# Final feed-forward output stage: a PSUM pool of its own, and a last row tile accumulated and normalised by column halves

A Trainium2 kernel in Tile, reviewed for correctness before it was run.

## The reference

~~~python
import math
import jax, jax.numpy as jnp
from jax import lax
import numpy as np
D_MODEL = 1024
BATCH = 1
SEQ = 512
DEPTH = 2
GRID_W = 64
CTX_LEN = 256
MIX_W = D_MODEL
DA_HEAD_DIM = 64
DA_W = MIX_W // 2
DA_HEADS = DA_W // (2 * DA_HEAD_DIM)
FN_W = MIX_W - DA_W
FN_GROUPS = 4
FN_GW = FN_W // FN_GROUPS
Q_BLOCK = 128
ROPE_THETA = 10000.0
ROPE_AXIS_DIM = DA_HEAD_DIM // 2
HY_FILTER_EMB = 33
HY_FILTER_HIDDEN = 64
HY_DECAY_TARGET = 1e-2
HY_FAST_DECAY = 0.3
HY_SLOW_DECAY = 1.5
FFN_HIDDEN = ((8 * D_MODEL // 3 + 127) // 128) * 128
N_MOD = 6
LN_EPS = 1e-5
F32 = jnp.float32
kernel_name = 'hybrid_diffattn_fnet_hyena_convffn_dit'
def layer_norm(x, g=None, b=None):
    xf = x.astype(F32)
    mu = jnp.mean(xf, -1, keepdims=True)
    var = jnp.mean(jnp.square(xf - mu), -1, keepdims=True)
    y = (xf - mu) * lax.rsqrt(var + LN_EPS)
    if g is not None:
        y = y * g.astype(F32) + b.astype(F32)
    return y.astype(x.dtype)
def ada_params(cvec, w, b):
    m = jax.nn.silu(cvec) @ w + b
    return jnp.split(m[..., None, :], N_MOD, axis=-1)
def modulate(x, shift, scale):
    return layer_norm(x) * (1 + scale) + shift
def dwconv3(u, w, b):
    up = jnp.pad(u, ((0, 0), (1, 1), (0, 0)))
    return up[:, :-2] * w[0] + up[:, 1:-1] * w[1] + up[:, 2:] * w[2] + b
def axial_rope_angles(rows):
    pos_r = jnp.repeat(jnp.arange(rows, dtype=F32), GRID_W)
    pos_c = jnp.tile(jnp.arange(GRID_W, dtype=F32), rows)
    inv = ROPE_THETA ** (-jnp.arange(0, ROPE_AXIS_DIM, 2, dtype=F32) / ROPE_AXIS_DIM)
    return jnp.concatenate([pos_r[:, None] * inv, pos_c[:, None] * inv], -1)
def _rotate(xs, ang):
    x1, x2 = jnp.split(xs, 2, axis=-1)
    cos = jnp.cos(ang)[None, :, None, :].astype(xs.dtype)
    sin = jnp.sin(ang)[None, :, None, :].astype(xs.dtype)
    return jnp.concatenate([x1 * cos - x2 * sin, x2 * cos + x1 * sin], -1)
def rope_2d(x, ang):
    n = ang.shape[-1] // 2
    xr, xc = jnp.split(x, 2, axis=-1)
    return jnp.concatenate([_rotate(xr, ang[:, :n]), _rotate(xc, ang[:, n:])], -1)
def lambda_init(layer_idx):
    return 0.8 - 0.6 * math.exp(-0.3 * layer_idx)
def _split_qk(t):
    B, L, _ = t.shape
    t = t.reshape(B, L, DA_HEADS, 2, DA_HEAD_DIM)
    return t[..., 0, :], t[..., 1, :]
def diff_attention(q1, q2, k1, k2, v, lam):
    B, Lq, H, d = q1.shape
    nb = Lq // Q_BLOCK
    scale = d ** -0.5
    def to_blocks(q):
        return q.reshape(B, nb, Q_BLOCK, H, d).transpose(1, 0, 2, 3, 4)
    def block(qs):
        a1, a2 = qs
        s1 = jnp.einsum('bqhd,bkhd->bhqk', a1, k1).astype(F32) * scale
        s2 = jnp.einsum('bqhd,bkhd->bhqk', a2, k2).astype(F32) * scale
        p = jax.nn.softmax(s1, axis=-1) - lam * jax.nn.softmax(s2, axis=-1)
        return jnp.einsum('bhqk,bkhe->bqhe', p.astype(v.dtype), v)
    o = lax.map(block, (to_blocks(q1), to_blocks(q2)))
    return o.transpose(1, 0, 2, 3, 4).reshape(B, Lq, H, v.shape[-1])
def head_rmsnorm(o, g, post):
    of = o.astype(F32)
    y = of * lax.rsqrt(jnp.mean(of * of, -1, keepdims=True) + LN_EPS) * g.astype(F32) * post
    return y.astype(o.dtype)
def fourier_mix(f):
    B, L, _ = f.shape
    g = f.astype(F32).reshape(B, L, FN_GROUPS, FN_GW)
    return jnp.fft.fftn(g, axes=(1, 3), norm='ortho').real.reshape(B, L, FN_W).astype(f.dtype)
def diff_fourier_mixer(h_lat, h_ctx, w_in, w_out, lq1, lk1, lq2, lk2, subln_g, lam_init, ang, ctx_out):
    B, L, _ = h_lat.shape
    Lc = h_ctx.shape[1]
    lam = (jnp.exp(jnp.sum(lq1.astype(F32) * lk1.astype(F32)))
           - jnp.exp(jnp.sum(lq2.astype(F32) * lk2.astype(F32))) + lam_init)
    post = 1.0 - lam_init
    kv_c = h_ctx @ w_in[:, DA_W:3 * DA_W]
    k1c, k2c = _split_qk(kv_c[..., :DA_W])
    v_c = kv_c[..., DA_W:].reshape(B, Lc, DA_HEADS, 2 * DA_HEAD_DIM)
    p = h_lat @ w_in
    q, k, v, f = jnp.split(p, [DA_W, 2 * DA_W, 3 * DA_W], axis=-1)
    q1, q2 = _split_qk(q)
    k1, k2 = _split_qk(k)
    q1, q2, k1, k2 = rope_2d(q1, ang), rope_2d(q2, ang), rope_2d(k1, ang), rope_2d(k2, ang)
    v = v.reshape(B, L, DA_HEADS, 2 * DA_HEAD_DIM)
    K1 = jnp.concatenate([k1c, k1], axis=1)
    K2 = jnp.concatenate([k2c, k2], axis=1)
    V = jnp.concatenate([v_c, v], axis=1)
    o = head_rmsnorm(diff_attention(q1, q2, K1, K2, V, lam), subln_g, post).reshape(B, L, DA_W)
    y_lat = jnp.concatenate([o, fourier_mix(f)], axis=-1) @ w_out
    y_ctx = None
    if ctx_out:
        q1c, q2c = _split_qk(h_ctx @ w_in[:, :DA_W])
        oc = head_rmsnorm(diff_attention(q1c, q2c, k1c, k2c, v_c, lam), subln_g, post).reshape(B, Lc, DA_W)
        y_ctx = jnp.concatenate([oc, fourier_mix(h_ctx @ w_in[:, 3 * DA_W:])], axis=-1) @ w_out
    return y_lat, y_ctx
def hyena_filter_freq(L, w1, b1, w2, b2, w3, b3, freq, w4):
    t = jnp.linspace(0.0, 1.0, L, dtype=F32)[:, None]
    bands = (HY_FILTER_EMB - 1) // 2
    w = 2.0 * math.pi * jnp.arange(L, dtype=F32)[:, None] / L
    fb = jnp.linspace(1e-4, bands - 1, bands, dtype=F32)[None, :]
    z = jnp.concatenate([t, jnp.cos(fb * w), -jnp.sin(fb * w)], axis=-1)
    fr = freq.astype(F32)
    hdn = jnp.sin(fr * (z @ w1.astype(F32) + b1.astype(F32)))
    hdn = jnp.sin(fr * (hdn @ w2.astype(F32) + b2.astype(F32)))
    hdn = jnp.sin(fr * (hdn @ w3.astype(F32) + b3.astype(F32)))
    h = (hdn @ w4.astype(F32)).reshape(L, 2, D_MODEL)
    min_decay = math.log(HY_DECAY_TARGET) / HY_SLOW_DECAY
    max_decay = math.log(HY_DECAY_TARGET) / HY_FAST_DECAY
    deltas = jnp.abs(jnp.linspace(min_decay, max_decay, D_MODEL, dtype=F32))
    h = h * jnp.exp(-t * deltas)[:, None, :]
    hf, hb = h[:, 0], h[:, 1]
    k2 = jnp.concatenate([hf, jnp.zeros((1, D_MODEL), F32), hb[1:][::-1]], axis=0)
    k2 = k2 / jnp.sum(jnp.abs(k2), axis=0, keepdims=True)
    return jnp.fft.rfft(k2, axis=0)
def hyena_mixer(h, w_in, conv_w, conv_b, filt, d_skip, w_out):
    L = h.shape[1]
    u = dwconv3(h @ w_in, conv_w, conv_b)
    x0, x1, v = jnp.split(u, 3, axis=-1)
    v = v * x1
    k_f = hyena_filter_freq(L, *filt)
    vf = v.astype(F32)
    y = jnp.fft.irfft(jnp.fft.rfft(vf, n=2 * L, axis=1) * k_f[None], n=2 * L, axis=1)[:, :L]
    y = (y + vf * d_skip.astype(F32)).astype(h.dtype)
    return (y * x0) @ w_out
def conv_ffn(h, w_in, conv_w, conv_b, w_out):
    u = dwconv3(h @ w_in, conv_w, conv_b)
    a, g = jnp.split(u, 2, axis=-1)
    return (jax.nn.gelu(a, approximate=False) * g) @ w_out
def setup_inputs(seed: int = 0) -> dict:
    key = jax.random.key(seed)
    ks = jax.random.split(key, 34)
    n_even = (DEPTH + 1) // 2
    n_odd = DEPTH // 2
    beta = (8 * DEPTH) ** -0.25
    D = D_MODEL
    F = FFN_HIDDEN
    H = HY_FILTER_HIDDEN
    def nrm(k, shape, s):
        return jax.random.normal(k, shape, F32) * s
    return {
        'x': nrm(ks[0], (BATCH, SEQ, D), 1.0),
        'c': nrm(ks[1], (BATCH, D), 1.0),
        'ctx': nrm(ks[2], (BATCH, CTX_LEN, D), 1.0),
        'c_ctx': nrm(ks[3], (D,), 1.0),
        'mod_w': nrm(ks[4], (DEPTH, D, N_MOD * D), D ** -0.5),
        'mod_b': nrm(ks[5], (DEPTH, N_MOD * D), 0.02),
        'ln1_g': 1.0 + nrm(ks[6], (DEPTH, D), 0.02),
        'ln1_b': nrm(ks[7], (DEPTH, D), 0.02),
        'ln2_g': 1.0 + nrm(ks[8], (DEPTH, D), 0.02),
        'ln2_b': nrm(ks[9], (DEPTH, D), 0.02),
        'ffn_w_in': nrm(ks[10], (DEPTH, D, 2 * F), D ** -0.5),
        'ffn_conv_w': nrm(ks[11], (DEPTH, 3, 2 * F), 3 ** -0.5),
        'ffn_conv_b': nrm(ks[12], (DEPTH, 2 * F), 0.02),
        'ffn_w_out': nrm(ks[13], (DEPTH, F, D), beta * F ** -0.5),
        'da_w_in': nrm(ks[14], (n_even, D, 3 * DA_W + FN_W), D ** -0.5),
        'da_w_out': nrm(ks[15], (n_even, MIX_W, D), beta * MIX_W ** -0.5),
        'da_lam_q1': nrm(ks[16], (n_even, DA_HEAD_DIM), 0.1),
        'da_lam_k1': nrm(ks[17], (n_even, DA_HEAD_DIM), 0.1),
        'da_lam_q2': nrm(ks[18], (n_even, DA_HEAD_DIM), 0.1),
        'da_lam_k2': nrm(ks[19], (n_even, DA_HEAD_DIM), 0.1),
        'da_subln_g': 1.0 + nrm(ks[20], (n_even, 2 * DA_HEAD_DIM), 0.02),
        'hy_w_in': nrm(ks[21], (n_odd, D, 3 * MIX_W), D ** -0.5),
        'hy_conv_w': nrm(ks[22], (n_odd, 3, 3 * MIX_W), 3 ** -0.5),
        'hy_conv_b': nrm(ks[23], (n_odd, 3 * MIX_W), 0.02),
        'hy_f_w1': nrm(ks[24], (n_odd, HY_FILTER_EMB, H), HY_FILTER_EMB ** -0.5),
        'hy_f_b1': nrm(ks[25], (n_odd, H), 0.1),
        'hy_f_w2': nrm(ks[26], (n_odd, H, H), H ** -0.5),
        'hy_f_b2': nrm(ks[27], (n_odd, H), 0.1),
        'hy_f_w3': nrm(ks[28], (n_odd, H, H), H ** -0.5),
        'hy_f_b3': nrm(ks[29], (n_odd, H), 0.1),
        'hy_f_freq': 1.0 + nrm(ks[30], (n_odd, H), 0.1),
        'hy_f_w4': nrm(ks[31], (n_odd, H, 2 * MIX_W), H ** -0.5),
        'hy_d': nrm(ks[32], (n_odd, MIX_W), 1.0),
        'hy_w_out': nrm(ks[33], (n_odd, MIX_W, D), beta * MIX_W ** -0.5),
    }
def reference(x, c, ctx, c_ctx, mod_w, mod_b, ln1_g, ln1_b, ln2_g, ln2_b,
              ffn_w_in, ffn_conv_w, ffn_conv_b, ffn_w_out,
              da_w_in, da_w_out, da_lam_q1, da_lam_k1, da_lam_q2, da_lam_k2, da_subln_g,
              hy_w_in, hy_conv_w, hy_conv_b, hy_f_w1, hy_f_b1, hy_f_w2, hy_f_b2,
              hy_f_w3, hy_f_b3, hy_f_freq, hy_f_w4, hy_d, hy_w_out):
    n_lat = x.shape[1]
    rows = n_lat // GRID_W
    ang = axial_rope_angles(rows)
    alpha = (2 * DEPTH) ** 0.25
    for i in range(DEPTH):
        even = i % 2 == 0
        ctx_out = any(j % 2 == 0 for j in range(i + 1, DEPTH))
        sh1, sc1, g1, sh2, sc2, g2 = ada_params(c, mod_w[i], mod_b[i])
        h_lat = modulate(x, sh1, sc1)
        if even or ctx_out:
            csh1, csc1, cg1, csh2, csc2, cg2 = ada_params(c_ctx, mod_w[i], mod_b[i])
            h_ctx = modulate(ctx, csh1, csc1)
        if even:
            e = i // 2
            y_lat, y_ctx = diff_fourier_mixer(h_lat, h_ctx, da_w_in[e], da_w_out[e],
                                              da_lam_q1[e], da_lam_k1[e], da_lam_q2[e], da_lam_k2[e],
                                              da_subln_g[e], lambda_init(i), ang, ctx_out)
        else:
            o = i // 2
            filt = (hy_f_w1[o], hy_f_b1[o], hy_f_w2[o], hy_f_b2[o], hy_f_w3[o], hy_f_b3[o],
                    hy_f_freq[o], hy_f_w4[o])
            y_lat = hyena_mixer(h_lat, hy_w_in[o], hy_conv_w[o], hy_conv_b[o], filt, hy_d[o], hy_w_out[o])
            if ctx_out:
                y_ctx = hyena_mixer(h_ctx, hy_w_in[o], hy_conv_w[o], hy_conv_b[o], filt, hy_d[o], hy_w_out[o])
        ffn = (ffn_w_in[i], ffn_conv_w[i], ffn_conv_b[i], ffn_w_out[i])
        x = layer_norm(alpha * x + g1 * y_lat, ln1_g[i], ln1_b[i])
        x = layer_norm(alpha * x + g2 * conv_ffn(modulate(x, sh2, sc2), *ffn), ln2_g[i], ln2_b[i])
        if ctx_out:
            ctx = layer_norm(alpha * ctx + cg1 * y_ctx, ln1_g[i], ln1_b[i])
            ctx = layer_norm(alpha * ctx + cg2 * conv_ffn(modulate(ctx, csh2, csc2), *ffn), ln2_g[i], ln2_b[i])
    return x
_drawn_inputs = setup_inputs
def setup_inputs(seed=0):
    import zlib
    import numpy as np
    out = dict(_drawn_inputs(seed))
    spreads = {}
    factors = {'ffn_conv_b': 6.882,
     'da_lam_q1': 3.562,
     'da_lam_q2': 4.619,
     'da_lam_k2': 3.627,
     'da_subln_g': 28.643,
     'hy_conv_b': 4.877,
     'hy_f_b1': 4.554,
     'hy_f_freq': 7.137}
    for name, (base, spread) in spreads.items():
        noise = np.random.default_rng([zlib.crc32(name.encode()), seed]).standard_normal(out[name].shape)
        drawn = base * np.exp(spread * noise) if base else spread * noise
        out[name] = __import__('jax').numpy.asarray(drawn.astype(out[name].dtype))
    for name, factor in factors.items():
        out[name] = (out[name] * factor).astype(out[name].dtype)
    return out
~~~

## The kernel before

This version passed the check below.

Parts that the change does not touch are left out, as marked.

~~~python
import math
from contextlib import ExitStack, contextmanager
import numpy as np
import concourse.bass as bass
import concourse.tile as tile
from concourse import mybir
from concourse.masks import make_identity
F32 = mybir.dt.float32
F32R = mybir.dt.float32r
AF = mybir.ActivationFunctionType
ALU = mybir.AluOpType
AX = mybir.AxisListType
PSUM = bass.MemoryType.PSUM
DRAM = bass.MemoryType.DRAM
D = 1024
L = 512
LC = 256
KD = D // 128
FH = 2816
NF = FH // 128
NH = 4
EPS = 1e-5
ALPHA = 4.0**0.25
LAM0 = 0.2
POST = 0.8
TWO_PI = 2.0 * math.pi
MAGIC = 12582912.0
# ... lines 28 to 93 left out
def layouts(I):
    A = {}
# ... lines 96 to 140 left out
class Trunk:
    WB = 4
    NS = 6
    EARLY = 2
    slot = 0
    ATT = "SFLV.SFLVM.VSFLM.SFLVM.SFLVM.SFLVM.SFLVM.SFLVM.SFLVM.LVMS.SFFLVM.SFLVMF.SLVM.SFLVM.SFLVM.SVFLM"
    HY = "GPGSIPSPISPGISGxI"
    def __init__(self, tc, I, out, dbg=None):
        self.tc, self.nc, self.I, self.out, self.dbg = tc, tc.nc, I, out, dbg or {}
    def dump(self, name, ap):
        if name in self.dbg:
            self.nc.sync.dma_start(self.dbg[name], ap)
    def pool(self, name, bufs=1, **kw):
        return self.tc.tile_pool(name=name, bufs=bufs, reuse_waits="tile", **kw)
    def bank(self, tag, bufs, name, n=1):
        shape = [128, 512] if n == 1 else [128, n, 512]
        return self.ps.tile(shape, F32, tag=tag, bufs=bufs, name=name)
    def big(self, name, slot=None):
        if slot is None:
            slot = self.slot % 4
            self.slot += 1
        return self.bank(f"big{slot}", 1, name, 2)
    def h_tiles(self, name):
        return tuple(
            Halves([self.H.tile([128, 4, L], F32R, tag=f"h{x}{i}", name=f"{name}{x}{i}") for i in range(2)])
            for x in "hl"
        )
    def raw(self, src, name):
        t = self.W.tile([128, 2048], F32, tag="raw", bufs=3, name=name)
        self.nc.sync.dma_start(t if len(src.shape) == 2 else t.rearrange("p (k d) -> p k d", k=2), src)
        return t
    def constant(self, pool, src, shape, name, **kw):
        ts = []
        for i in range(2):
            t = pool.tile(shape, F32R, name=f"{name}{i}", **kw)
# ... lines 176 to 189 left out
    def wtile(self, tag, shape, name):
# ... lines 191 to 193 left out
        for pool, bufs in self.rings:
            if n < bufs:
                return pool.tile(shape, F32R, tag=tag, bufs=bufs, name=name)
            n -= bufs
    def wsplit(self, raw, name, take=(None, None)):
# ... lines 199 to 204 left out
        return hs, ls
    def mm3(self, ps, lh, ll, rh, rl, first=True, last=True):
        mm = self.nc.tensor.matmul
        mm(ps, ll, rh, start=first, stop=False, skip_group_check=True)
# ... lines 209 to 219 left out
    def tiny(self, tag, n):
        t = self.sm.tile([128, n], F32, tag=tag, bufs=2, name=tag)
        return [t[:, i : i + 1] for i in range(n)]
    def rstd(self, r, var, eps, scale=1.0):
        nc = self.nc
        nc.scalar.activation(r, var, AF.Sqrt, bias=eps, scale=scale)
        nc.vector.reciprocal(r, r)
    def mod_jobs(self, l, piece):
        nc = self.nc
        acc = self.cst.tile([128, D], F32, tag="acc", name=f"acc{l}{piece}")
# ... lines 230 to 244 left out
        if piece in (2, 5):
            g = self.cst.tile([128, D], F32, tag="gate", name=f"g{l}{piece}")
# ... lines 247 to 252 left out
        else:
# ... lines 254 to 260 left out
            o = MODB0 + (l * 6 + piece) * 8
            nc.vector.tensor_tensor(m, ps[:, 0:16:2], self.pp[:, o : o + 8], op=ALU.add)
            if piece in (1, 4):
                nc.vector.tensor_scalar(m, m, 1.0, None, op0=ALU.add)
            self.mods[l, piece, 0] = m
        yield
        yield
    def mod_queue(self, pieces):
        for l, piece in pieces:
            yield from self.mod_jobs(l, piece)
    def mod_step(self, n=1):
        for _ in range(int(2 * n)):
            next(self.modq, None)
    def mod(self, l, piece):
        while (l, piece, 0) not in self.mods:
            next(self.modq)
        return self.mods[l, piece, 0]
    def mod_tile(self, l, piece, s):
        return self.cst.tile([128, KD], F32, tag=f"mod{piece}{s}", name=f"mod{l}{piece}{s}")
    def ln_rows(self, l, which, scale):
        rows = []
        for i in range(2):
            t = self.rows.tile([128, D], F32, tag=f"row{i}", name=f"ln{l}{which}{i}")
            self.nc.sync.dma_start(t, self.I["ln"][l, 2 * which + i : 2 * which + i + 1].broadcast_to((128, D)))
            if scale != 1.0:
                self.nc.gpsimd.tensor_scalar(t, t, scale, 0.0, op0=ALU.mult, op1=ALU.add)
            rows.append(t)
        return rows
    def run(self):
        nc, tc, I = self.nc, self.tc, self.I
        with ExitStack() as es:
            enter = es.enter_context
            self.cst = enter(tc.tile_pool(name="cst", bufs=1))
            self.sm = enter(tc.tile_pool(name="sm", bufs=1))
            self.W = enter(tc.tile_pool(name="W", bufs=1))
            self.rings, self.turn = [(self.W, self.WB)], {}
            self.H = enter(tc.tile_pool(name="H", bufs=1))
            self.dr = enter(tc.tile_pool(name="dr", bufs=1, space=DRAM))
            self.mods = {}
            self.modq = self.mod_queue([(0, 4), (0, 3)])
            hp = enter_pool(self.pool("hc", side="right"))
            ch = hp.pool.tile([128, KD, LC], F32R, name="ch")
            cl = hp.pool.tile([128, KD, LC], F32R, name="cl")
            mp = enter_pool(self.pool("mT"))
            mT = Cols(mp.pool, [4, 5, 6, 7, 0, 1, 2, 3], "mT")
            with tc.tile_pool(name="ps0", bufs=1, space=PSUM) as self.ps:
                with self.pool("start") as sp:
                    th, tl = self.start(sp)
            with self.pool("ps1", space=PSUM) as self.ps:
                self.spare = lambda name: self.bank("pj", 2, name)
                with self.pool("att") as self.p:
                    fp, rest = self.attention(th, tl, ch, cl, mT, hp)
                fp.close()
            wp = enter_pool(self.pool("W2", side="right"))
            self.rings.append((wp.pool, 1))
            xp = enter_pool(self.pool("X0", side="right"))
            xd = [self.dr.tile([4, 128, D], F32, name=f"xd{i}") for i in range(3)]
            xs = Rows(self, xp.pool, lambda t: I["x"][t * 128 : (t + 1) * 128], xd[0], 2)
            pp = enter_pool(self.pool("ps2", space=PSUM))
            self.ps = pp.pool
            self.spare = lambda name: self.big(name)[:, 0]
            with self.pool("s1") as self.sp, self.pool("tmp1") as self.tmp, self.pool("rows1") as self.rows:
                th, tl = self.h_tiles("f0")
                self.mixed(0, rest, xs, th, tl)
            mp.close()
            self.modq = self.mod_queue([(0, 5), (1, 1), (1, 0), (1, 4), (1, 3)])
            xp.close()
            fp = enter_pool(self.pool("filt", side="right"))
            with self.pool("hid0") as hp, self.pool("u0") as self.tmp:
                hid = self.ffn_in(0, hp, th, tl, self.filters(fp.pool, hp))
                fp.close()
                xp = enter_pool(self.pool("X2", side="right"))
                xs = Rows(self, xp.pool, lambda t: xd[0][t], xd[1], 2)
                wx = enter_pool(self.pool("W4", side="right"))
                th, tl = self.ffn_out(0, hp, hid, xs, "m1", wx.pool)
                wx.close()
            xp.close()
            self.modq = self.mod_queue([(1, 2)])
            vp = enter_pool(self.pool("yx"))
            y = Cols(vp.pool, range(KD), "yx")
            with self.pool("hy") as p:
                pp, rest = self.hyena(p, th, tl, y, pp)
            pp.close()
            xp = enter_pool(self.pool("X1", side="right"))
            xs = Rows(self, xp.pool, lambda t: xd[1][t], xd[2], 2)
            pp = enter_pool(self.pool("ps4", space=PSUM))
            self.ps = pp.pool
            self.spare = lambda name: self.big(name)[:, 0]
            with self.pool("tmp2") as self.tmp, self.pool("s2") as self.sp, self.pool("rows2") as self.rows:
                th, tl = self.h_tiles("f1")
                self.mixed(1, rest, xs, th, tl)
            vp.close()
            self.modq = self.mod_queue([(1, 5)])
            xp.close()
            with self.pool("hid1") as hp, self.pool("u1") as self.tmp:
                hid = self.ffn_in(1, hp, th, tl, iter(()))
                xp = enter_pool(self.pool("X3", side="right"))
                xs = Rows(self, xp.pool, lambda t: xd[2][t], None, 4)
                self.ffn_out(1, hp, hid, xs, None)
            xp.close()
            pp.close()
            wp.close()
    def start(self, p):
        nc, I = self.nc, self.I
        c16 = self.sm.tile([16, 128], F32, name="c16")
        nc.scalar.dma_start(c16, I["cc"])
        self.pp = self.cst.tile([128, I["pp"].shape[1]], F32, name="pp")
        xn, mw = {}, {}
        def load_mods(piece, k):
            n = (1 - piece) * 4 + k // 2
            if n < 3:
                w = self.W.tile([128, 2, D], F32, tag="raw", bufs=3, name=f"mw0{piece}{k}")
            else:
                w = p.tile([128, 2, D], F32, tag=f"mw{n}", name=f"mw0{piece}{k}")
            nc.sync.dma_start(w, I["modw"][0, piece, k : k + 2].rearrange("k p d -> p k d"))
            for i in range(2):
                mw[piece, k + i] = w[:, i]
        def load_x(i):
            xn[i] = p.tile([128, 2, D], F32, tag=f"xn{i}", name=f"xin{i}")
            nc.sync.dma_start(xn[i], I["x"][256 * (i - 1) : 256 * i].rearrange("(t p) d -> p t d", p=128))
        for n, (piece, k) in enumerate((q, k) for q in (1, 0) for k in range(0, KD, 2)):
            load_mods(piece, k)
            if n in (1, 3):
                load_x((n + 1) // 2)
        nc.scalar.dma_start(self.pp, I["pp"])
        self.ident = self.cst.tile([128, 128], F32, name="ident")
        make_identity(nc, self.ident)
        self.ones = self.cst.tile([128, 2], F32, name="ones")
        nc.vector.memset(self.ones, 1.0)
        self.eps = self.cst.tile([128, 2], F32, name="eps")
        nc.vector.memset(self.eps[:, 0:1], EPS)
        nc.vector.memset(self.eps[:, 1:2], EPS * ALPHA * ALPHA)
        nc.scalar.activation(c16, c16, AF.Silu)
        ps = self.bank("po", 1, "pc")
        nc.tensor.transpose(ps[:, 0:16], c16, self.ident[0:16, 0:16])
        self.cT = self.cst.tile([128, KD, 2], F32, name="cT")
# ... lines 397 to 400 left out
        def mods(piece):
            ps = self.bank("pm", 2, f"pm{piece}", 2)
            m2 = self.cst.tile([128, 2, 512], F32, tag=("gate", "acc")[piece], name=f"m2{piece}")[0:2]
            for c in range(0, KD, 2):
                for h in range(2):
                    for k in (c, c + 1):
                        w = mw[piece, k][:, h * 512 : (h + 1) * 512]
                        nc.tensor.matmul(ps[0:2, h], self.cT[:, k], w, start=(k == 0), stop=(k == KD - 1))
                yield
            nc.scalar.copy(m2[:, 0], ps[0:2, 0])
            nc.vector.tensor_copy(m2[:, 1], ps[0:2, 1])
            pt = self.bank("po", 1, f"pmt{piece}")
            o = MODB0 + piece * 8
            ms = [self.mod_tile(0, piece, i) for i in range(2)]
# ... lines 415 to 420 left out
            for i in range(2):
                nc.vector.tensor_tensor(ms[i], pt[:, i:16:2], self.pp[:, o : o + 8], op=ALU.add)
                if piece == 1:
                    nc.vector.tensor_scalar(ms[i], ms[i], 1.0, None, op0=ALU.add)
                self.mods[0, piece, i] = ms[i]
            yield
        def step(g, n):
            for _ in range(n):
                next(g, None)
        th, tl = self.h_tiles("m0")
        up = {}
        def lift(k):
            up[k] = self.bank("sc", 3, "pt")
            for t in range(4):
                nc.tensor.transpose(
                    up[k][:, t * 128 : (t + 1) * 128], xn[1 + t // 2][:, t % 2, k * 128 : (k + 1) * 128], self.ident
                )
        def fill(k):
            sc, sh = (self.mods[0, x, 0][:, k : k + 1] for x in (1, 0))
            f = p.tile([128, L], F32, tag="f1", bufs=2, name=f"f1{k}")
# ... lines 441 to 447 left out
        for _ in self.filter_head(p):
            pass
        step(ms, 1)
        norm(1)
# ... lines 452 to 463 left out
    def plain_norm(self, x, name):
        nc = self.nc
        st = self.sm.tile([128, 2, 8], F32, tag=f"st{name[-1]}", bufs=2, name="st" + name)
# ... lines 467 to 472 left out
    def gate_rows(self):
        nc = self.nc
        acc = self.cst.tile([128, D], F32, tag="acc", name="acc02")
# ... lines 476 to 486 left out
        g = self.cst.tile([128, D], F32, tag="gate", name="g02")
# ... lines 488 to 493 left out
    def context(self, xc, ch, cl):
        for half in range(2):
# ... lines 496 to 501 left out
            for k in range(4):
                kk = 4 * half + k
                sc, sh = (self.mods[0, x, 1][:, kk : kk + 1] for x in (1, 0))
                f = self.p.tile([128, LC], F32, tag="e0", bufs=2, name="fc")
                self.nc.scalar.activation(f, pt[:, k * LC : (k + 1) * LC], AF.Identity, scale=sc, bias=sh)
                self.split(ch[:, kk, :], cl[:, kk, :], f)
    def sine(self, p, ps, i, out):
        nc = self.nc
        ab = p.tile([128, 2, 256], F32, tag="ev", bufs=2, name=f"sa{i}")
# ... lines 511 to 518 left out
    def filter_head(self, p):
        nc, I = self.nc, self.I
        z = p.tile([66, 256], F32, tag="h", bufs=4, name="z")
        nc.scalar.dma_start(z, I["k_z"])
        fw = p.tile([128, 3, 128], F32, tag="h", bufs=4, name="fw")
        nc.scalar.dma_start(fw, I["fw"])
        fb = p.tile([128, 4], F32, name="fb")
# ... lines 526 to 529 left out
        for i in range(3):
            ps = self.bank("po", 1, "pz")[:, 0:256]
            nc.tensor.matmul(ps, fw[0:66, 0] if i == 0 else fw[:, i], cur, start=True, stop=True)
            nx = p.tile([128, 256], F32, tag="h", bufs=4, name=f"hd{i}")
            self.sine(p, ps, i, nx)
            cur = nx
        hi = p.tile([128, 256], F32R, tag="h", bufs=4, name="hdh")
        nc.scalar.copy(hi, cur)
        self.sub(cur, cur, hi)
        self.hst = self.cst.tile([128, 2, 256], F32R, name="hst")
# ... lines 540 to 544 left out
    def filters(self, p, hp):
# ... lines 546 to 551 left out
        self.kd = self.dr.tile([4, 4, 128, 2, 256], F32, name="kd")
        self.rn = self.cst.tile([128, KD, 2], F32, name="rn")
        fw4 = I["fw4"].rearrange("p (b c) -> p b c", b=2)
        yield
        for qt in range(4):
            cs = slice(qt * 256, (qt + 1) * 256)
            dec = p.tile([128, 4, 1, 256], F32, tag="dec", name=f"dec{qt}")
            nc.sync.dma_start(dec, I["k_decay"][qt])
            raw = p.tile([128, 2, 256], F32, tag="h", bufs=3, name=f"w4r{qt}")
            for i in range(2):
                nc.sync.dma_start(raw[i * 64 : (i + 1) * 64], fw4[:, :, cs])
            w4 = p.tile([128, 2, 256], F32, tag="h", bufs=3, name=f"w4{qt}")
            nc.vector.tensor_tensor(w4[:, 0], raw[:, 0], raw[:, 1], op=ALU.add)
            nc.vector.tensor_tensor(w4[:, 1], raw[:, 0], raw[:, 1], op=ALU.subtract)
            w4h, w4l = (p.tile([128, 2, 256], F32R, tag=f"w4{x}", name=f"w4{x}{qt}") for x in "hl")
            self.split(w4h, w4l, w4)
            hh, hl = (p.tile([128, 4, 2, 256], F32R, tag=f"h{x}", name=f"h{x}{qt}") for x in "hl")
            nacc = p.tile([128, 256], F32, tag="nacc", name=f"nacc{qt}")
            for half in range(2):
# ... lines 571 to 576 left out
                for e in range(2):
                    tt = 2 * half + e
                    h = p.tile([128, 2, 256], F32, tag="h", bufs=3, name=f"h{qt}{tt}")
# ... lines 580 to 594 left out
            for s, (q, o) in enumerate(((0, 3), (2, 1))):
                k2 = [p.tile([128, 2, 256], F32, tag=f"k2{i}", name=f"k2{qt}{s}{i}") for i in range(2)]
# ... lines 597 to 606 left out
                for r in range(2):
                    ps = pk[:, r].rearrange("p (e c) -> p e c", e=2)
                    ev = p.tile([128, 256], F32, tag="ev", name="ev")
# ... lines 610 to 627 left out
    def attention(self, th, tl, ch, cl, mT, hp):
        nc, I, p = self.nc, self.I, self.p
        rope = p.tile([128, 2, L], F32, name="rope")
        nc.scalar.dma_start(rope, I["k_rope"])
        lam = p.tile([128, 4, 64], F32, tag="kf", name="lam")
        nc.scalar.dma_start(lam, I["lam"].broadcast_to((128, 256)))
        nc.vector.tensor_tensor(lam[:, 0:2], lam[:, 0:2], lam[:, 2:4], op=ALU.mult)
        ls = self.sm.tile([128, 2], F32, name="ls")
        nc.vector.tensor_reduce(ls, lam[:, 0:2], axis=AX.X, op=ALU.add)
        nc.scalar.activation(ls, ls, AF.Exp)
        nlam = self.sm.tile([128, 1], F32, name="nlam")
        nc.vector.tensor_tensor(nlam, ls[:, 1:2], ls[:, 0:1], op=ALU.subtract)
        nc.vector.tensor_scalar(nlam, nlam, -LAM0, None, op0=ALU.add)
        gp = self.sm.tile([128, 1], F32, name="gp")
# ... lines 642 to 646 left out
        self.ql = [p.tile([128, L], F32R, name=f"ql{s}") for s in range(2)]
# ... lines 648 to 650 left out
        for i, _ in enumerate(self.project_qk(0, *src, between=lambda: self.context(xc, ch, cl))):
            if i == 0:
                for t in range(2):
                    xc.append(p.tile([128, D], F32, tag=f"pt{t}", name=f"xc{t}"))
# ... lines 655 to 659 left out
        def fillers():
# ... lines 661 to 667 left out
            ft = p.tile([128, 2, 2, 128], F32R, tag="rsw", name="fc")
# ... lines 669 to 677 left out
        for b, ops in enumerate(self.ATT.split(".")):
            h, t = divmod(b, 4)
            cur = None
            for op in ops:
                if op == "S":
                    if t == 0:
                        Q, K = self.split_qk(h)
# ... lines 685 to 704 left out
    def roped(self, ps, out, name):
        nc = self.nc
        s = self.p.tile([128, L], F32, tag="rsw", name=name)
# ... lines 708 to 711 left out
    def project_qk(self, h, ch, cl, th, tl, between=None):
# ... lines 713 to 717 left out
        q = p.tile([128, L], F32, tag="qr", name=f"qr{h}")
        self.roped(ps, q, f"q{h}")
        yield
        kf = p.tile([128, LC + L], F32, tag="kf", name=f"kf{h}")
# ... lines 722 to 731 left out
    def project_tokens(self, which, pair, srcs):
# ... lines 733 to 738 left out
        else:
            oh, ol = (p.tile([128, n, 256], F32R, tag=f"v{x}", bufs=2, name=name + x) for x in "hl")
# ... lines 741 to 754 left out
    def split_qk(self, h):
        nc, p = self.nc, self.p
        qr, kf = self.qk[h]
        Q, K = [], []
        for s in range(2):
            a, b = slice(64 * s, 64 * s + 64), slice(64 - 64 * s, 128 - 64 * s)
            qh = p.tile([128, L], F32R, tag=f"qh{s}", name=f"qh{h}{s}")
# ... lines 762 to 765 left out
            ks = p.tile([128, LC + L], F32R, tag=f"ks{s}", name=f"ks{h}{s}")
# ... lines 767 to 770 left out
        self.sums = self.sm.tile([128, 4], F32, tag="sums", bufs=2, name=f"sums{h}")
        return Q, K
    def softmax(self, h, t, Q, K):
        nc, p = self.nc, self.p
        LK = LC + L
# ... lines 776 to 788 left out
        for s in range(2):
            e.append(p.tile([128, LK], F32, tag=f"e{s}", bufs=2 - s, name=f"e{s}"))
# ... lines 791 to 795 left out
    def values(self, h, t, blk, e, sums, mT):
        nc, p = self.nc, self.p
        NK = (LC + L) // 128
        if t % 2 == 0:
            self.pt = [p.tile([128, NK, 256], F32R, tag=f"pt{i}", name=f"pt{h}{t}{i}") for i in range(2)]
        pth, ptl = self.pt
        for k in range(NK):
            ks = slice(k * 128, (k + 1) * 128)
            nc.tensor.transpose(blk[:, ks], e[:, ks], self.ident)
        os = slice((t % 2) * 128, (t % 2 + 1) * 128)
        self.split(pth[:, :, os], ptl[:, :, os], blk[:, 0 : NK * 128].rearrange("p (k q) -> p k q", k=NK))
        if t % 2 == 0:
            return None
        vh, vl = self.v[0, h // 2]
        vs = slice((h % 2) * 128, (h % 2) * 128 + 128)
        po = self.bank("pj", 2, "po")[:, 0:256]
        for k in range(NK):
            self.mm3(po, vh[:, k, vs], vl[:, k, vs], pth[:, k], ptl[:, k], k == 0, k == NK - 1)
        half = slice((t // 2) * 256, (t // 2 + 1) * 256)
        nc.scalar.copy(mT[:, h, half], po)
        if t == 1:
            self.sq = p.tile([128, L], F32, tag="sq", name=f"sq{h}")
        sq = self.sq
        nc.scalar.activation(sq[:, half], po, AF.Square)
        if t == 1:
            return None
        ps = self.bank("pj", 2, "prs")
        for t in range(4):
            nc.tensor.matmul(
# ... lines 825 to 833 left out
    def scale_heads(self, h, sums, mT):
        nc = self.nc
        pr = self.bank("pj", 2, "pr")
        for t in range(4):
            nc.tensor.matmul(
# ... lines 839 to 842 left out
    def fourier(self, pair, fx, fs, fc, mT):
        nc = self.nc
        ax = {}
        for g in range(2):
            pa = self.bank("pj", 2, "pa")
            for i in range(4):
                ns = slice(g * 128, (g + 1) * 128)
                self.mm3(pa, fx[0][:, i, ns], fx[1][:, i, ns], fs[0][:, i], fs[1][:, i], i == 0, i == 3)
            ax[g] = self.wtile("wl", [128, 2, L], f"ax{g}")
            self.split(ax[g][:, 0], ax[g][:, 1], pa)
        yield
        for g in range(2):
            f = mT[:, NH + 2 * pair + g]
            hi, lo = ax[g][:, 0], ax[g][:, 1]
            pr = self.bank("pj", 2, "pr")
            self.mm3(pr[:, 0:258], fc[0][:, 0], fc[1][:, 0], hi[:, 0:258], lo[:, 0:258])
            nc.scalar.copy(f[:, 0:257], pr[:, 0:257])
            pi = self.bank("pj", 2, "pi")
            self.mm3(pi[:, 0:256], fc[0][:, 1], fc[1][:, 1], hi[:, 256:512], lo[:, 256:512])
            nc.vector.tensor_tensor(f[:, 511:256:-1], f[:, 1:256], pi[:, 1:256], op=ALU.add)
            nc.vector.tensor_tensor(f[:, 1:256], f[:, 1:256], pi[:, 1:256], op=ALU.subtract)
        yield
    def ahead(self, srcs, name, th, tl):
        ws = [self.wsplit(self.raw(src, f"{name}{j}"), f"{name}{j}") for j, src in enumerate(srcs)]
        yield
        self.begun = [self.big("pf", 1 + j) for j in range(len(srcs))]
        for c, cols in enumerate((slice(0, 256), slice(256, 512))):
            for j, (w, ps) in enumerate(zip(ws, self.begun)):
                for i in range(2):
                    self.proj([(ps[:, i, cols], i, th, tl, cols)], w)
                if j == c == 0:
                    yield
        yield
    def out_stage(self, l, which, src, wsrc, order, pre, head, spill=None):
        nc = self.nc
        gate = self.mod(l, 5 if which else 2)
        n = len(order)
        ops = []
        def prepare(i, shared, spare):
            k = order[i]
            name = f"wo{l}{which}{k}"
            if i % 2 == 0:
                w = self.raw(wsrc[k // 2], name)
                for j in range(2):
                    ws = slice(j * D, (j + 1) * D)
                    nc.vector.tensor_tensor(w[:, ws], w[:, ws], gate, op=ALU.mult)
                take = [spare if i + j >= n - shared else None for j in range(2)]
                self.wo = list(zip(*self.wsplit(w, name, take)))
            if i < len(pre):
                sh, sl = pre[i]
            elif spill:
                sh = self.sp.tile([128, L], F32R, tag="sh", bufs=self.NS, name="sh")
                sl = spill() if i else self.cst.tile([128, L], F32R, tag="acc", name="sl")
            elif i >= n - (shared + 1) // 2:
                s = spare("s", [128, 2, L], name + "s")
                sh, sl = s[:, 0], s[:, 1]
            else:
                sh, sl = (self.sp.tile([128, L], F32R, tag=f"s{x}", bufs=3, name=f"s{x}") for x in "hl")
            self.split(sh, sl, src(k))
            ops.append((sh, sl, *self.wo[i % 2]))
        for i in range(len(pre)):
            prepare(i, 0, None)
        self.rstd(self.tiny("sv00", 8)[0], self.eps[:, 0:1], self.eps[:, 0:1])
        def rest(xs, th, tl, tail, shared, spare, nxt):
            lng, lnb = self.ln_rows(l, which, ALPHA if nxt else 1.0)
            py = [self.big(f"py{t}", t) for t in range(4)]
            self.slot = 3
            def accumulate(t, k):
                sh, sl, wh, wl = ops[k]
                ts = slice(t * 128, (t + 1) * 128)
                for i, (a, b) in enumerate(((sl, wh), (sh, wl), (sh, wh))):
                    for h in range(2):
                        nc.tensor.matmul(
                            py[t][:, h], a[:, ts], b[:, h * 512 : (h + 1) * 512], start=(k == 0 and i == 0),
                            stop=(k == n - 1 and i == 2), skip_group_check=True,
                        )
            def finish(t):
                self.norm_tile(l, which, t, py[t], xs[t], junk, lng, lnb, th, tl)
                xs.done(t)
                if nxt and t >= 2:
                    next(nxt)
            for i in range(n):
                if i >= len(pre):
                    prepare(i, shared, spare)
                if head <= i + 1 <= n - tail:
                    for t in range(4):
                        for j in range(0 if i + 1 == head else i, i + 1):
                            accumulate(t, j)
                if which:
                    self.mod_step(1)
            if nxt:
                next(nxt)
            junk = self.cst.tile([128, 2, 512], F32, tag="acc", name=f"junk{l}{which}")
            for t in range(4):
                for i in range(n - tail, n):
                    accumulate(t, i)
                if t:
                    finish(t - 1)
            finish(3)
        return rest
    def norm_tile(self, l, which, t, py, x, junk, lng, lnb, th, tl):
        nc = self.nc
        final = th is None
        e = self.eps[:, 0:1] if final else self.eps[:, 1:2]
        name = f"{l}{which}{t}"
        y = self.tmp.tile([128, D], F32, tag="tmp0", bufs=2, name="y" + name)
        s1, m1, v1, r1, s2, m2, v2, r2 = self.tiny(f"sv{t % 2}{t // 2}", 8)
        xh, yh = (a.rearrange("p (a b) -> p a b", a=2) for a in (x, y))
        al = 1.0 if l or which else ALPHA
        nc.vector.scalar_tensor_tensor(yh, xh, al, py, op0=ALU.mult, op1=ALU.add, accum_out=s1)
        nc.vector.tensor_scalar(m1, s1, -1.0 / D, None, op0=ALU.mult)
        nc.scalar.activation(junk, yh, AF.Square, bias=m1, accum_out=v1)
        self.rstd(r1, v1, self.eps[:, 0:1], 1.0 / D)
        nc.vector.scalar_tensor_tensor(x, y, m1, lng, op0=ALU.add, op1=ALU.mult)
        nc.vector.scalar_tensor_tensor(
            x, x, r1, lnb, op0=ALU.mult, op1=ALU.add, **({} if final else {"accum_out": s2})
        )
        if final:
            nc.sync.dma_start(self.out[0, t * 128 : (t + 1) * 128], x)
            return
        nl, sc, sh = (l, 4, 3) if which == 0 else (l + 1, 1, 0)
        sc, sh = self.mod(nl, sc), self.mod(nl, sh)
        nc.vector.tensor_scalar(m2, s2, -1.0 / D, None, op0=ALU.mult)
        nc.scalar.activation(y, x, AF.Square, bias=m2, accum_out=v2)
        self.rstd(r2, v2, e, 1.0 / D)
        nc.vector.tensor_tensor(m2, m2, r2, op=ALU.mult)
        nc.scalar.activation(y, x, AF.Identity, scale=r2, bias=m2)
        pt = self.big("pt", 0)
        for k in range(KD):
            nc.tensor.transpose(
                pt[:, k // 4, (k % 4) * 128 : (k % 4 + 1) * 128], y[:, k * 128 : (k + 1) * 128], self.ident
            )
        ts = slice(t * 128, (t + 1) * 128)
        fs = []
        for e in range(2):
            f = self.tmp.tile([128, 4, 128], F32, tag="tmp1", bufs=2, name=f"f{name}{e}")
# ... lines 979 to 986 left out
            fs.append(f)
        for f, a in zip(fs, (slice(0, 4), slice(4, 8))):
            self.fence = self.split(th[:, a, ts], tl[:, a, ts], f)
    def mixed(self, l, rest, xs, th, tl):
        with self.pool(f"W3{l}") as pool:
            spare = lambda tag, shape, name, dt=F32R: pool.tile(shape, dt, tag="w3", bufs=10, name=name)
            g = self.ahead([self.I["ffi"][l, j] for j in range(self.EARLY)], f"wi{l}", th, tl)
            rest(xs, th, tl, 6, 5, spare, g)
    def conv(self, ps, col, out):
        nc = self.nc
        w = self.pp[:, col : col + 4]
        nc.scalar.activation(out, ps, AF.Identity, scale=w[:, 1:2], bias=w[:, 3:4])
        nc.vector.scalar_tensor_tensor(out[:, 1:], ps[:, : L - 1], w[:, 0:1], out[:, 1:], op0=ALU.mult, op1=ALU.add)
# ... lines 1000 to 1002 left out
    def ffn_in(self, l, hp, th, tl, side):
        nc, I = self.nc, self.I
        hid = []
        self.scratch = lambda shape, name, dt=F32: hp.tile(shape, dt, tag="hid", bufs=NF // 2, name=name)
        next(side, None)
        for j in range(NF):
            if j < self.EARLY:
                ps = self.begun[j]
            else:
                with self.behind(j < self.EARLY + 2):
                    w = self.wsplit(self.raw(I["ffi"][l, j], f"wi{l}{j}"), f"wi{l}{j}")
                ps = self.big("pf")
                for i in range(2):
                    self.proj([(ps[:, i], i, th, tl, slice(0, L))], w)
            for _ in range(2 if j >= self.EARLY else 0):
                next(side, None)
            u = self.tmp.tile([128, 2, L], F32, tag=f"tmp{j % 2}", bufs=2, name="u")
            for i in range(2):
# ... lines 1021 to 1030 left out
        for _ in side:
            pass
        self.mod_step(40)
        return hid
    def ffn_out(self, l, hp, hid, xs, nxt, extra=None):
        I = self.I
        n = [0]
        def spare(tag, shape, name, dt=F32R):
            n[0] += 1
            if extra and n[0] <= 4:
                return extra.tile(shape, dt, tag="w4", bufs=4, name=name)
            return hp.tile(shape, dt, tag="hid", bufs=NF // 2, name=name)
        more = 1 if extra else 0
        with self.pool(f"s{l}") as self.sp, self.pool(f"rowsf{l}") as self.rows:
            src = lambda k: hid[k // 2][:, k % 2]
            th, tl, g = None, None, None
            if nxt:
                th, tl = self.h_tiles(nxt)
                g = self.ahead([I["hyxv"][j] for j in range(2)], "wv", th, tl)
            self.out_stage(l, 1, src, I["ffo"][l], range(NF), [], 1)(xs, th, tl, 5 + more, 4 + more, spare, g)
        return th, tl
    def hyena(self, p, th, tl, y, pp):
# ... lines 1053 to 1056 left out
        def project(qt):
            v = p.tile([128, 2, L], F32, tag="v", bufs=2, name=f"v{qt}")
            pmh = p.tile([128, 4, 256], F32R, tag="pmh", name=f"pmh{qt}")
            pml = p.tile([128, 4, 256], F32R, tag="pml", name=f"pml{qt}")
            for jj in range(2):
# ... lines 1062 to 1067 left out
                u = p.tile([128, L], F32, tag="u", bufs=2, name="u")
# ... lines 1069 to 1075 left out
                f = p.tile([128, 2, 256], F32, tag="f", name="f")
# ... lines 1077 to 1089 left out
        def spectra(qt, v, pmh, pml):
            yh = p.tile([128, 8, 256], F32R, tag="yh", name=f"yh{qt}")
            yl = p.tile([128, 8, 256], F32R, tag="yl", name=f"yl{qt}")
            for q in range(4):
                kk = p.tile([128, 2, 256], F32, tag="kk", bufs=2, name="kk")
                nc.sync.dma_start(kk, self.kd[qt, q])
                ps = self.bank("sp", 2, "puw", 2)[:, :, 0:256]
                for uw in range(2):
                    pm = 2 * (uw ^ (q // 2))
# ... lines 1099 to 1104 left out
                a = p.tile([128, 2, 256], F32, tag="ya", name="ya")
                b = p.tile([128, 2, 256], F32, tag="yb", name="yb")
                nc.vector.tensor_tensor(a, ps, kk[:, 0:1].broadcast_to((128, 2, 256)), op=ALU.mult)
                nc.vector.tensor_tensor(b, ps, kk[:, 1:2].broadcast_to((128, 2, 256)), op=ALU.mult)
                nc.vector.tensor_tensor(a[:, 0], a[:, 0], b[:, 1], op=ALU.add)
                nc.vector.tensor_tensor(a[:, 1], a[:, 1], b[:, 0], op=ALU.subtract)
                self.split(yh[:, 2 * q : 2 * q + 2], yl[:, 2 * q : 2 * q + 2], a)
            return qt, v, yh, yl
        def gates(qt):
            with self.behind(qt == 0):
                w = self.wsplit(self.raw(I["hyx0"][qt], f"wx{qt}"), f"wx{qt}")
            if qt:
                ps = [self.bank("px", 4, "px") for _ in range(2)]
            else:
                big = self.big("px")
                ps = [big[:, i] for i in range(2)]
                self.proj([(ps[i], i, th, tl, al) for i in range(2)], w)
            for i in range(2):
# ... lines 1123 to 1125 left out
        def invert(qt, v, yh, yl):
            for jj in range(2):
                j = 2 * qt + jj
                js = slice(jj * 128, (jj + 1) * 128)
                ps = self.bank("sp", 2, "psd", 2)
                for sd in range(2):
                    for q in range(4):
# ... lines 1133 to 1136 left out
                o = p.tile([128, L], F32, tag="o", name="o")
                sm = p.tile([128, 256], F32, tag="sm", name="sm")
                nc.scalar.mul(sm, ps[:, 0, 0:256], self.rn[:, j, 0:1])
                dd = ps[:, 1, 0:256]
                nc.vector.scalar_tensor_tensor(o[:, 0:256], dd, self.rn[:, j, 0:1], sm, op0=ALU.mult, op1=ALU.add)
                nc.vector.scalar_tensor_tensor(
                    o[:, 511:255:-1], dd, self.rn[:, j, 1:2], sm, op0=ALU.mult, op1=ALU.add
                )
                self.dump(f"yc{j}", o)
                dj = self.pp[:, HD0 + j : HD0 + j + 1]
                nc.vector.scalar_tensor_tensor(o, v[:, jj], dj, o, op0=ALU.mult, op1=ALU.add)
                nc.vector.tensor_tensor(y[:, j], o, y[:, j], op=ALU.mult)
        parts, specs, count = {}, {}, dict.fromkeys("GPSI", 0)
        for op in self.HY:
            if op == "x":
                sh, sl = (p.tile([128, 2, L], F32R, tag=f"pm{x}", name=f"pre{x}") for x in "hl")
# ... lines 1153 to 1159 left out
            elif op == "P":
                parts[qt] = project(qt)
                if qt == 0:
                    pp.close()
                    pp = enter_pool(self.pool("ps3", space=PSUM))
                    self.ps = pp.pool
                    self.spare = lambda name: self.bank("sp", 2, name, 2)[:, 0]
            elif op == "S":
                specs[qt] = spectra(qt, *parts[qt])
            else:
                invert(*specs[qt])
        self.mod_step(40)
        return pp, rest
class Cols:
    def __init__(self, pool, order, name):
        self.pool, self.name = pool, name
        self.tiles = {k: pool.tile([128, L], F32, tag="col", bufs=KD, name=f"{name}{k}") for k in order}
    def spill(self):
        return self.pool.tile([128, L], F32R, tag="col", bufs=KD, name=self.name + "l")
    def __getitem__(self, at):
        p, k, *rest = at
        return self.tiles[k][(p, *rest)]
class Rows:
    def __init__(self, k, pool, src, dst, bufs):
        self.k, self.pool, self.src, self.dst, self.bufs, self.tiles = k, pool, src, dst, bufs, {}
        for t in range(bufs):
            self.load(t)
    def load(self, t):
        self.tiles[t] = self.pool.tile([128, D], F32, tag=f"x{t % self.bufs}", name=f"x{t}")
        self.k.nc.sync.dma_start(self.tiles[t], self.src(t))
    def __getitem__(self, t):
        return self.tiles[t]
    def done(self, t):
        if self.dst is not None:
            self.k.nc.sync.dma_start(self.dst[t], self.tiles[t])
        if t + self.bufs < 4:
            self.load(t + self.bufs)
class Halves:
    def __init__(self, tiles):
        self.tiles = tiles
    def __getitem__(self, at):
        p, k, *rest = at
        if isinstance(k, slice):
            return self.tiles[k.start // 4][(p, slice(None), *rest)]
        return self.tiles[k // 4][(p, k % 4, *rest)]
class enter_pool:
    def __init__(self, cm):
        self.cm = cm
        self.pool = cm.__enter__()
    def close(self):
        self.cm.__exit__(None, None, None)
def kernel(**inputs):
    import concourse.bacc as bacc
# ... lines 1213 to 1216 left out
    for name, a in {**given, **shape_constants()}.items():
        arrays["in_" + name] = np.ascontiguousarray(a)
        aps[name] = nc.dram_tensor("in_" + name, a.shape, mybir.dt.from_np(a.dtype), kind="ExternalInput").ap()
    out = nc.dram_tensor("out", (1, L, D), F32, kind="ExternalOutput").ap()
# ... lines 1221 to 1224 left out
~~~

## The change

The end of the kernel is serial: the last row tile's matmuls must all finish before its layer norm can begin. The change gives that tile two one-bank PSUM tiles in a new pool and finishes its accumulation one 512-column half at a time. The residual add and `bn_stats` of the first half can then run while TensorE still works on the second. The last tile's norm becomes `bn_stats`/`bn_aggr` plus two fused vector passes per half, and the two output halves leave on two DMA queues.

~~~diff
--- before.py
+++ after.py
@@ -353,8 +353,11 @@
             self.modq = self.mod_queue([(1, 5)])
             xp.close()
             with self.pool("hid1") as hp, self.pool("u1") as self.tmp:
                 hid = self.ffn_in(1, hp, th, tl, iter(()))
+                pp.close()
+                pp = enter_pool(self.pool("ps5", space=PSUM))
+                self.ps = pp.pool
                 xp = enter_pool(self.pool("X3", side="right"))
                 xs = Rows(self, xp.pool, lambda t: xd[2][t], None, 4)
                 self.ffn_out(1, hp, hid, xs, None)
             xp.close()
@@ -904,15 +907,16 @@
             prepare(i, 0, None)
         self.rstd(self.tiny("sv00", 8)[0], self.eps[:, 0:1], self.eps[:, 0:1])
         def rest(xs, th, tl, tail, shared, spare, nxt):
             lng, lnb = self.ln_rows(l, which, ALPHA if nxt else 1.0)
-            py = [self.big(f"py{t}", t) for t in range(4)]
+            last = [] if nxt else [Pair([self.bank(f"last{h}", 1, f"py3{h}") for h in range(2)])]
+            py = [self.big(f"py{t}", t) for t in range(4 - len(last))] + last
             self.slot = 3
-            def accumulate(t, k):
+            def accumulate(t, k, hs=(0, 1)):
                 sh, sl, wh, wl = ops[k]
                 ts = slice(t * 128, (t + 1) * 128)
                 for i, (a, b) in enumerate(((sl, wh), (sh, wl), (sh, wh))):
-                    for h in range(2):
+                    for h in hs:
                         nc.tensor.matmul(
                             py[t][:, h], a[:, ts], b[:, h * 512 : (h + 1) * 512], start=(k == 0 and i == 0),
                             stop=(k == n - 1 and i == 2), skip_group_check=True,
                         )
@@ -933,14 +937,43 @@
             if nxt:
                 next(nxt)
             junk = self.cst.tile([128, 2, 512], F32, tag="acc", name=f"junk{l}{which}")
             for t in range(4):
+                if nxt is None and t == 3:
+                    break
                 for i in range(n - tail, n):
                     accumulate(t, i)
                 if t:
                     finish(t - 1)
-            finish(3)
+            if nxt is None:
+                finish(2)
+                halves = self.last_tile(py[3], xs[3], lng, lnb)
+                for h in range(2):
+                    for i in range(n - tail, n):
+                        accumulate(3, i, (h,))
+                    next(halves)
+                for _ in halves:
+                    pass
+            else:
+                finish(3)
         return rest
+    def last_tile(self, py, x, lng, lnb):
+        nc = self.nc
+        y = self.tmp.tile([128, D], F32, tag="tmp0", bufs=2, name="ylast")
+        st = self.sm.tile([128, 2, 8], F32, tag="st0", bufs=2, name="stlast")
+        mu, var, r = (st[:, 0, 6:7], st[:, 0, 7:8], st[:, 1, 6:7])
+        cs = [slice(h * 512, (h + 1) * 512) for h in range(2)]
+        for h in range(2):
+            nc.vector.tensor_tensor(y[:, cs[h]], x[:, cs[h]], py[:, h], op=ALU.add)
+            nc.vector.bn_stats(st[:, h, 0:6], y[:, cs[h]])
+            yield
+        nc.vector.bn_aggr(st[:, 0, 6:8], st[:, :, 0:6])
+        self.rstd(r, var, self.eps[:, 0:1])
+        for h in range(2):
+            a = y[:, cs[h]]
+            nc.vector.scalar_tensor_tensor(a, a, mu, lng[:, cs[h]], op0=ALU.subtract, op1=ALU.mult)
+            nc.vector.scalar_tensor_tensor(a, a, r, lnb[:, cs[h]], op0=ALU.mult, op1=ALU.add)
+            (nc.sync, nc.scalar)[h].dma_start(self.out[0, 384:512, cs[h]], a)
     def norm_tile(self, l, which, t, py, x, junk, lng, lnb, th, tl):
         nc = self.nc
         final = th is None
         e = self.eps[:, 0:1] if final else self.eps[:, 1:2]
@@ -1193,8 +1226,13 @@
         if self.dst is not None:
             self.k.nc.sync.dma_start(self.dst[t], self.tiles[t])
         if t + self.bufs < 4:
             self.load(t + self.bufs)
+class Pair:
+    def __init__(self, tiles):
+        self.tiles = tiles
+    def __getitem__(self, at):
+        return self.tiles[at[1]][at[0]]
 class Halves:
     def __init__(self, tiles):
         self.tiles = tiles
     def __getitem__(self, at):
~~~

## The check

The check is the build for the chip, then a run in the instruction-level simulator with its race detector on. The run must end, and the outputs must be finite and agree with the reference within bounds. The ways it can end:

A. it passes
B. a data race: two accesses to the same memory (SBUF, PSUM or DRAM) that nothing orders, a PSUM bank conflict among them
C. a semaphore race: a wait that different increments can meet, or an increment or clear that is not ordered with a wait and can change what the wait sees
D. deadlock or hang: instructions wait on each other for ever, whether the build finds the cycle, the simulator stops, or the run times out
E. NaN or inf turns up in an output or on the way
F. wrong values: finite, but they differ from the reference by more than the check allows
G. a read of memory that was never written or still holds another tile's data, or an access out of bounds
H. the build refuses the kernel: no space, an operand or instruction that the hardware rules do not allow, or a check of the builder such as low-precision accumulation
I. the chip stops the program with an error

## The review, before the run

**PSUM space.** `ps4` holds `big0`..`big3`, two banks each, which is all 8 banks. The new `ps5` receives `big0`..`big2` (6 banks) plus `last0` and `last1` (`[128, 512]` fp32, one 2 KiB bank each), again 8. A stray `big3` would overflow it, and `self.slot = 3` makes the next unnumbered `big()` ask for exactly that tag, so each caller matters:
- `norm_tile` takes `self.big("pt", 0)` only after the `if final: ... return`.
- `ahead` runs only when `nxt` is set.
- The modulation queue reaches PSUM through `self.spare`. For layer 1 it holds only `(1, 5)`, and `ffn_in` ends with `self.mod_step(40)`, 80 `next` calls, before `pp.close()`. Part of `mod_jobs` is hidden, but one piece should not need 80 steps. The later `self.mod_step(1)` calls then find an empty generator, and `self.mod(l, 5)` finds its entry.

**Pool swap.** `ps4` closes while `hid1` and `u1` are open. `hyena` already does the same inside `with self.pool("hy")`, so cross-space closing order is accepted. All `ps4` tiles, `self.begun` included, have their last use traced by the end of `ffn_in`. The first matmuls into `ps5` wait for the readers of the old tiles, and those readers depend only on earlier matmuls. No cycle appears. The final `pp.close()` closes the rebound `ps5`.

**Accumulation.** Here n = 22, tail = 5, shared = 4. Tile 3 receives k = 0..16 with `hs=(0, 1)` in the main loop, then k = 17..21 for h = 0, then for h = 1. Each half gets 22×3 = 66 matmuls. `start` occurs once per bank, at k = 0, i = 0, and `stop` once. The PSUM page of the Trainium skill says a starting matmul clears the written bits of its own bank only, so the halves cannot disturb each other. `Pair.__getitem__` maps `[:, h]` to `tiles[h][:]`, `[128, 512]`, matching the old slice.

**Bank conflict.** VectorE reads `last0` while TensorE writes `last1`. These are separate tiles in separate banks, and the read of `last0` is traced after its last matmul.

**Generator.** The first `next` does the add and statistics of half 0, the second does half 1, and the drain loop does the rest. Tiles 0, 1 and 2 each get one `finish`. `break` at t = 3 skips no accumulation, since the halves loop performs it. The other stages have `nxt` set and keep their old path.

**SBUF.** `ylast` is the fourth `tmp0` tile of this stage with two slots. It follows tile 1's `y`, whose readers do not depend on tile 3's matmuls. `xs[3]` exists because `Rows(..., None, 4)` loads all four tiles. The omitted `xs.done(3)` would do nothing. `junk` is not used by the last tile.

**Uninitialised reads.** `bn_aggr` reads `st[:, :, 0:6]` after both halves wrote it. Mean and variance go to `st[:, 0, 6:8]` and the reciprocal root to `st[:, 1, 6:7]`, with no overlap. `plain_norm` allocates the same `[128, 2, 8]` shape under `st{name[-1]}` with two buffers.

**Numerics.** The incoming rows already carry ALPHA, since `ln_rows` scaled them and `al` is 1.0 for l = 1, so `x + py` is right. The two 512-column statistics aggregate to a mean and population variance over 1024. `rstd` adds EPS with scale 1.0, matching the old sum of squares with scale 1/D. `(a - mu) * lng`, then `* r + lnb`, is the wanted affine norm.

**Operand rules.** Only one PSUM input appears in the `tensor_tensor`. All SBUF operands start at partition 0. The DMAs do no cast.

**Output.** Rows 0..383 come from `norm_tile`. Rows 384..511 come in two disjoint column halves on the sync and scalar queues, each after its VectorE write. Nothing overwrites `ylast` afterwards.

**Least trusted place.** This is the PSUM budget of `ps5`, because it rests on the modulation queue being empty and on no unnumbered `big()` call following. The hidden lines make that very likely but not fully visible.

Chances: A 0.89, B 0.02, C 0.01, D 0.02, E 0.01, F 0.02, G 0.01, H 0.02, I 0.00.

Forecast: A.

## The result

The version passed the check. It also gave the right result on a Trainium2 chip.

## Which parts matter

Each of these was run through the same check:

- the change without its part at lines 357 to 357 (from `xp = enter_pool(self.pool("X3", side="right"))`) of the kernel before: was refused by the build ("ValueError: Not enough space for pool "ps4" with 20 kb per partition, max_allocated=0 in MemoryType.PSUM. There was 8 banks left /   Pool allocated at kernel.py:1243 /   line 1257, in kernel: Trunk(tc, aps, out).run()")

## Why

**PSUM budget, which decides the build.** PSUM offers 8 banks of 2 KiB per partition. `ps4` already uses all of them: `big0` to `big3` at two banks each. The new line `last = [] if nxt else [Pair([self.bank(f"last{h}", 1, f"py3{h}") for h in range(2)])]` adds two one-bank tags.

In one pool that makes 4×4 + 2×2 = 20 KiB. The run without the inserted pool swap was refused with exactly this figure: `Not enough space for pool "ps4" with 20 kb per partition`. With the swap, `ps5` sees only `big0` to `big2` and the two `last` tags: 12 + 4 = 16 KiB.

The budget holds because `py` stops at `range(4 - len(last))` and nothing later asks for `big3`. `self.slot = 3` would send the next unnumbered `big()` to that tag. `norm_tile` and `ahead` pass slot numbers (0, and 1 and 2), so they would not ask for `big3`, and neither call is reached here: `norm_tile` returns at `if final:` before `self.big("pt", 0)`, and `ahead` needs `nxt`. The modulation queue, whose PSUM request lies in lines left out, is the caller that could go through the unnumbered `self.spare`, and `self.mod_step(40)` runs before `pp.close()`. The accepted build is consistent with no `big3` request reaching `ps5`.

**The swap itself.** `pp.close()` comes after `ffn_in` has traced its last use of the old banks. `self.ps = pp.pool` redirects `bank`, and through it `big` and `self.spare`. Omitting that assignment would have left later tiles pointed at the closed pool (not run).

**Accumulation of tile 3.** With n = 22 and tail = 5, both halves receive k = 0 to 16 in the main loop and k = 17 to 21 through `accumulate(3, i, (h,))`. That is 22×3 = 66 matmuls per bank, with `start` true once. The Trainium skill's page "PSUM — Partial Sum Buffer" says a first matmul clears the written bits of its own bank, in the quadrants it writes. Finishing half 0 before half 1 therefore upsets neither sum.

**Reads against writes.** `last_tile` is a generator, so creating `halves` executes nothing. Each `next(halves)` follows all five tail accumulations of its half, so the `tensor_tensor` on `py[:, h]` is traced after that bank's last matmul. Calling `next` before the inner loop would have read a sum lacking five terms and given finite wrong values (not run). VectorE's read of `last0` and TensorE's writes to `last1` touch different banks.

**Nothing left undone.** The loop breaks at t = 3, a trip that would also have called `finish(2)`; the explicit `finish(2)` replaces it. `for _ in halves: pass` runs the aggregation and both stores. Dropping either would leave rows of `out` unwritten (not run).

**Numerics.** `bn_aggr` gives mean and variance over two equal halves of 512, so `rstd` uses scale 1.0 where the old path divided a sum of squares by D. The plain add is right because `ln_rows` already applied ALPHA to these rows and the old path uses `al` = 1.0 for l = 1.

**Not settled.** No run shows whether two separate tiles were needed, rather than one two-bank tile read half by half. No run shows how much time the change saves or how far the outputs lie from the bounds.

## On a chip

The result states that this version also gave the right values on a Trainium2 chip, so correctness there rests on that run. Whether the VectorE work on half 0 really overlaps the matmuls of half 1, and what it gains, rests on nothing shown.

## The review in hindsight

The forecast was right. The deciding step was the bank count: "`big0`..`big2` (6 banks) plus `last0` and `last1` (`[128, 512]` fp32, one 2 KiB bank each), again 8". The run without the pool swap bears this arithmetic out, since its 20 kb is those 8 banks plus the missing `big3`.

The review then closed the consequence as well: it listed the later callers of PSUM and gave a line against each. Of these, the modulation queue alone could have asked for `big3`, through the unnumbered `self.spare`; `norm_tile` names slot 0 and `ahead` slots 1 and 2, so those two lines were not needed for the budget. It named this budget as the least trusted place, and it is the one place where a run with a part left out is shown to fail.

The counts of 66 matmuls per half and one `finish` for each of tiles 0 to 2 follow from the code as printed. No real flaw stands out. The claim about the modulation queue leaned on lines that are left out, and the review said so.

## What to carry to other kernels

When a change adds a tag to a PSUM pool that is already full, sum all tags of that pool in banks: the run without the new pool was refused for 20 kb against 8 banks. After moving to a new pool, check every later caller that may still ask for an old tag. When an accumulation is split by columns and the halves' groups are open at the same time, each with its own starting matmul, put the halves in separate banks and count one starting matmul for each, because a starting matmul clears the written bits of its whole bank in the quadrants it writes.
